# A change to a kernel

A Trainium2 kernel in raw Bass. Each change is traced through the code before it is run; then its result is given, and at the end why.

## The inputs

From the reference program:

~~~python
D_MODEL = 1024
BATCH = 1
SEQ = 256
DEPTH = 2
N_A_LAYERS = DEPTH // 2
N_B_LAYERS = DEPTH - N_A_LAYERS
POOL_WINDOWS = (2, 4, 8, 16)
N_POOL_GROUPS = len(POOL_WINDOWS)
POOL_GROUP = D_MODEL // N_POOL_GROUPS
HEAD_DIM = 64
N_HEADS = D_MODEL // HEAD_DIM
MOBA_BLOCK = 256
MOBA_TOPK = 3
Q_BLOCK = 128
NUM_BUCKETS = 32
MAX_DISTANCE = 128
D_FF = -(-8 * D_MODEL // (3 * 256)) * 256
EPS = 1e-6
DEPTH_2 = 1
F32 = jnp.float32
RMS_EPS = 1e-6
N_ATTN_HEADS = 8
ATTN_HEAD_DIM = 64
ATTN_W = N_ATTN_HEADS * ATTN_HEAD_DIM
IDX_HEADS = 16
IDX_DIM = 32
IDX_Q = IDX_HEADS * IDX_DIM
TOPK_MAX = 256
Q_BLOCK_2 = 64
N_BUCKETS = 32
RWKV_HEADS = 8
RWKV_HEAD = 64
RWKV_W = RWKV_HEADS * RWKV_HEAD
DECAY_LORA = 64
ICLR_LORA = 64
GATE_LORA = 128
RWKV_IN = 3 * RWKV_W + DECAY_LORA + ICLR_LORA + GATE_LORA
GN_EPS = 64e-5
RWKV_START = 3 * ATTN_W + IDX_Q + IDX_DIM + IDX_HEADS
N_IN = RWKV_START + RWKV_IN + 2 * D_MODEL
N_EXPERTS = 64
N_GROUPS = 8
TOPK_GROUPS = 4
MOE_TOPK = 8
def setup_inputs(seed=0):
    out = dict(first_inputs(seed))
    for name, value in second_inputs(seed + 1).items():
        if name != "x":
            out[name + "_2"] = value
    return out
def setup_inputs(seed=0):
    import zlib
    import numpy as np
    out = dict(_drawn_inputs(seed))
    spreads = {}
    factors = {'norm1_g_2': 2.681,
     'k_k_2': 47.576,
     'k_a_2': 4.667,
     'lnx_g_2': 30.829,
     'lnx_b_2': 23.595,
     'final_g_2': 7.565,
     'norm2_g_2': 4.289}
    for name, (base, spread) in spreads.items():
        noise = np.random.default_rng([zlib.crc32(name.encode()), seed]).standard_normal(out[name].shape)
        drawn = base * np.exp(spread * noise) if base else spread * noise
        out[name] = jnp.asarray(drawn.astype(out[name].dtype))
    for name, factor in factors.items():
        out[name] = (out[name] * factor).astype(out[name].dtype)
    return out
~~~

## The kernel

This version passes the check below. Parts that the changes do not touch are left out, as marked.

~~~python
import math
from contextlib import ExitStack
import numpy as np
import concourse.bass as bass
from concourse import mybir
F32 = mybir.dt.float32
BF16 = mybir.dt.bfloat16
F32R = mybir.dt.float32r
I32 = mybir.dt.int32
ALU = mybir.AluOpType
ACT = mybir.ActivationFunctionType
AX_XYZ = mybir.AxisListType.XYZ
AX_X = mybir.AxisListType.X
P = 128
T = 256
TB = T // P
D = 1024
KC = D // P
D_FF = 2816
FFN_CHUNKS = D_FF // P
# ... lines 21 to 36 left out
TILE = KC * P
SLOT = 3 * TILE
RING = 11
S_FFN1 = 0
S_KVQ = S_FFN1 + FFN_CHUNKS
S_O = S_KVQ + 8
S_FFN2 = S_O + 3
S_WIN = S_FFN2 + FFN_CHUNKS
# ... lines 45 to 51 stand in the diff
ADA_PLACE = [7, 8, 9, 10] + [4, 5, 6, 7, 8, 9] + [0, 1, 2, 3, 8, 9]
ADA_BEFORE = [0] * 4 + [S_KVQ] * 6 + [S_WIN] * 6
LOADS = [PLACE[:n + 1].count(PLACE[n]) + sum(p == PLACE[n] and b <= n for p, b in zip(ADA_PLACE, ADA_BEFORE)) for n in range(N_SLOTS)]
ADA_LOADS = [PLACE[:b].count(p) + ADA_PLACE[:a + 1].count(p) for a, (p, b) in enumerate(zip(ADA_PLACE, ADA_BEFORE))]
# ... lines 56 to 58 left out
GATE_UP = KC * 2 * EXPERT_FF
UNITS = 4
CAP = 64
PAIRS = EXPERTS // 2
QUADS = EXPERTS // 4
OCTET = 8
OCTETS = EXPERTS // OCTET
NOT_CHOSEN = 1024
VEC_PARTS = [("norm_mixer0", 8), ("norm_mixer1", 8), ("norm_ffn0", 8), ("norm_ffn1", 8), ("pool_scale", 8),
             ("kv_norm", 8), ("final_norm", 8), ("norm1_g", 8), ("norm2_g", 8), ("final_g", 8), ("c", 8),
             ("ada_b", 48), ("tshift_mu", 14), ("decay_w0", 4), ("iclr_a0", 4), ("k_k", 4), ("k_a", 4),
             ("r_k", 4), ("lnx_g", 4), ("lnx_b", 4)]
VEC = {}
_n = 0
for _name, _w in VEC_PARTS:
    VEC[_name] = (_n, _n + _w)
    _n += _w
N_VEC = _n
# ... lines 77 to 83 stand in the diff
    CONST[_name] = (_n, _n + _w)
    _n += _w
N_CONST = _n
def constants():
    c = np.zeros((P, N_CONST), np.float32)
    def put(name, a):
        c[:, CONST[name][0]:CONST[name][1]] = a
    put("ident", np.eye(P))
# ... lines 92 to 96 left out
    put("first", two((s // 2 == t // 2) & (s > t)))
    put("first_t", two((s // 2 == t // 2) & (s < t)))
    put("levels_t", np.concatenate([two((s // (2 * b) == t // (2 * b)) & (s // b % 2 == 0) & (t // b % 2 == 1)) for b in LEVELS], 1))
    put("eye", two(s == t))
    q = np.arange(P)[:, None]
    k = np.arange(T)[None, :]
    put("causal", np.concatenate([np.where(k <= q + P, 0.0, MASKED), np.where(k[:, :P] <= q, 0.0, MASKED)], 1))
# ... lines 104 to 110 stand in the diff
    n = np.maximum(dist, 0)
    half = BUCKETS // 2
    far = half + (np.log(np.maximum(n, half).astype(np.float32) / np.float32(half)) / np.float32(math.log(MAX_DISTANCE / half)) * half).astype(np.int32)
    bucket = np.where(n < half, n, np.minimum(far, BUCKETS - 1))
    m = np.zeros((BUCKETS + 1, 2 * T), np.float32)
    m[bucket, np.arange(2 * T)] = dist >= 0
# ... lines 117 to 122 left out
def build(nc, xT, vec, consts, selector, inv_count, pool_w, ws, ada, rel, lora, router, router_bias, experts, final_row, out):
# ... lines 124 to 126 left out
    with ExitStack() as ctx:
        def sb(name, shape, dt=F32):
            return ctx.enter_context(nc.sbuf_tensor(name, shape, dt))
        def sem(name):
            return ctx.enter_context(nc.semaphore(name))
        ring_at = -(-nc.sbuf_base // 32) * 32
        ring = sb("ring", [P, RING * SLOT])
# ... lines 134 to 136 left out
        vecs = sb("vecs", [P, N_VEC])
        con = sb("con", [P, N_CONST])
# ... lines 139 to 143 left out
        mod = sb("mod", [P, 48])
        scale1 = sb("scale1", [P, KC])
        scale2 = sb("scale2", [P, KC])
        relw = sb("relw", [BUCKETS + 1, HEADS_1 + HEADS_2])
        banks = ctx.enter_context(nc.psum_tensor("banks", [P, 8, 512], F32))
        B = [banks[:, i, :] for i in range(8)]
        def view(lo, *dims, base=scr):
            n = int(np.prod(dims))
            v = base[:, lo:lo + n]
            if len(dims) == 2:
                return v.rearrange("p (a b) -> p a b", a=dims[0])
            if len(dims) == 3:
                return v.rearrange("p (a b c) -> p a b c", a=dims[0], b=dims[1])
            return v
# ... lines 158 to 163 left out
        def cst(name):
            return con[:, CONST[name][0]:CONST[name][1]]
# ... lines 166 to 188 left out
        hq_hi = slot_lo[PLACE[S_KVQ + 1]][:, 0:KC * T].rearrange("p (c t) -> p c t", c=KC)
        hq_lo = rounded("hq_lo", scr_at + 4 * 2048, KC * T).rearrange("p (c t) -> p c t", c=KC)
        v_hi = [rounded(f"v_hi{q}", scr_at + 4 * at, 2 * TILE) for q, at in enumerate((6400, 10496))]
        v_lo = [rounded(f"v_lo{g}", ring_at + 4 * (SLOT * PLACE[S_KVQ] + 2 * TILE * g), 2 * TILE) for g in range(KC // 2)]
        kq_hi = [slot_lo[PLACE[S_KVQ]][:, q * TILE:(q + 1) * TILE] for q in range(3)]
        o1_hi = slot_lo[2][:, 0:KC * T].rearrange("p (c t) -> p c t", c=KC)
# ... lines 195 to 201 stand in the diff
        ikr, iw = view(6144, T), view(6400, TB, IDX_HEADS)
        zr = view(6432, ZR, T + 1)
        sig_a, sig_r = view(10032, KC, T), view(12080, KC, T)
        o2, rw = view(0, AC, T), view(1024, AC, T)
# ... lines 206 to 252 left out
        def unit(u):
            lo = (7, 9, 0, 2)[u] * SLOT
# ... lines 255 to 277 left out
        LAST = [(tb, slice(half * 512, (half + 1) * 512)) for half in range(2) for tb in range(TB)]
# ... lines 279 to 281 left out
        landed = [sem(f"weights_landed{i}") for i in range(RING)]
        w_used = sem("weights_used")
        x_loaded, vec_loaded, const_loaded, sel_loaded, pool_loaded = (sem(s) for s in ("x_loaded", "vec_loaded", "const_loaded", "sel_loaded", "pool_loaded"))
        sq_ready, ss_ready, rt_ready, h_ready, x_ready = (sem(s) for s in ("sq_ready", "ss_ready", "rt_ready", "h_ready", "x_ready"))
        ones_ready, pe_step, line_copied, line_stored, bias_loaded = (sem(s) for s in ("ones_ready", "pe_step", "line_copied", "line_stored", "bias_loaded"))
        pool_d, pool_y = sem("pool_d"), sem("pool_y")
        gu_ready, gr_ready, sig_ready, act_ready = (sem(s) for s in ("gu_ready", "gr_ready", "sig_ready", "act_ready"))
# ... lines 289 to 295 stand in the diff
        iw_turned, iw_ready = sem("iw_turned"), sem("iw_ready")
        shifted, lora_in, lora_out, decay_ready, iclr_ready = (
            sem(n) for n in ("shifted", "lora_in", "lora_out", "decay_ready", "iclr_ready"))
        DECAY_RATES, DECAY_SUMS, DECAY_POWERS = 1, 2, 3
        bonus_used, head_terms_ready, head_sums_ready, roots_ready = (sem(n) for n in ("bonus_used", "head_terms_ready", "head_sums_ready", "roots_ready"))
        KK_SQ, BONUS_IN, GN_CENTRED, GN_SQ = 1, 2, 3, 4
        KK_ROOT, GN_ROOT, GN_INVERSE = 1, 2, 3
        tilde_ready, turned, turned_used = (sem(n) for n in ("tilde_ready", "turned", "turned_used"))
        pair_ready, pair_used, level_m, level_x, x_copied, level_d, inv_ready = (
            sem(n) for n in ("pair_ready", "pair_used", "level_m", "level_x", "x_copied", "level_d", "inv_ready"))
        rhs_ready, rhs_copied, u_ready, u_copied, g_ready, state_ready, y_ready, y_copied = (
            sem(n) for n in ("rhs_ready", "rhs_copied", "u_ready", "u_copied", "g_ready", "state_ready", "y_ready", "y_copied"))
        rw_ready = sem("rw_ready")
        KK_SUM, BONUS_SUM, GN_SUM, GN_VAR, GN_FACTOR = 1, 2, 3, 4, 5
        br_ready, mixed_ready, both_ready = sem("br_ready"), sem("mixed_ready"), sem("both_ready")
        logits_ready, scores_ready, scores_turned, gates_ready, gates_turned, gates_copied, gates_stored = (
            sem(n) for n in ("logits_ready", "scores_ready", "scores_turned", "gates_ready", "gates_turned", "gates_copied", "gates_stored"))
        shared_landed, shared_gated, tok_turned, tok_hi_ready, tok_lo_ready = (sem(n) for n in ("shared_landed", "shared_gated", "tok_turned", "tok_hi_ready", "tok_lo_ready"))
        X_TURNS = 4
        mask_ready, rank_ready, beyond_ready, beyond_sum, flag_ready = (sem(n) for n in ("mask_ready", "rank_ready", "beyond_ready", "beyond_sum", "flag_ready"))
        gu_landed, down_landed = [sem(f"gu_landed{u}") for u in range(UNITS)], [sem(f"down_landed{u}") for u in range(UNITS)]
        pick_turned, spread_ready = sem("pick_turned"), sem("spread_ready")
        pick_ready, gather_ready, gather_copied = sem("pick_ready"), sem("gather_ready"), sem("gather_copied")
        pair_gu, pair_sig, pair_act, pair_turned, pair_act_t, pair_down, pair_hi, pair_lo, pair_spread = (
            sem(n) for n in ("pair_gu", "pair_sig", "pair_act", "pair_turned", "pair_act_t", "pair_down", "pair_hi", "pair_lo", "pair_spread"))
        wb_landed = [sem(f"wb_landed{u}") for u in range(UNITS)]
        ALL_DOWN = 16 * EXPERTS // UNITS
        base_scaled, base_ready, z_final_ready = (sem(n) for n in ("base_scaled", "base_ready", "z_final_ready"))
        unit_used, dense_gu, dense_sig, dense_step, dense_act = (sem(n) for n in ("unit_used", "dense_gu", "dense_sig", "dense_step", "dense_act"))
        h_hi_ready, h_lo_ready = sem("h_hi_ready"), sem("h_lo_ready")
        kvq_w_hi, kvq_w_lo, win_w_hi, win_w_lo = (sem(n) for n in ("kvq_weights_hi", "kvq_weights_lo", "win_weights_hi", "win_weights_lo"))
        gu_hi_ready, gu_lo_ready, down_hi_ready, down_lo_ready = (sem(n) for n in ("gu_hi_ready", "gu_lo_ready", "down_hi_ready", "down_lo_ready"))
        dve_step, act_step = sem("dve_step"), sem("act_step")
# ... lines 329 to 354 left out
        def tile_masks(name, lo=0, n=NCH * AC):
            a = CONST[name][0] + lo
            return con[:, a:a + CH].unsqueeze(1).broadcast_to([P, n, CH])
        H_BASE = {2: 8, 5: 24, 6: 32}
        SQ_BASE = {0: 0, 1: 4, 2: 8, 3: 12, 4: 16, 6: 20, 7: 24}
        X_BASE = {1: 0, 2: 4, 3: 8, 4: 12, 6: 16, 7: 20}
# ... lines 361 to 371 stand in the diff
            return B[5 + u % 2] if u < U_Z else PROJ_BANKS[u % 3]
        BR_GROUP = 48
# ... lines 374 to 378 left out
        def win_lo_of(i):
            if W_V <= i < W_Q:
                return v2_lo_cols[:, (i - W_V) * TILE:(i - W_V + 1) * TILE]
            place, cols = win_tile(i)
# ... lines 383 to 385 left out
        IW_AT, IDX_AT, LO_AT, LORA_AT, DECAY_AT, KK_AT, KK_SQRT_AT, EXP_AT, BONUS_AT = 3, (8, 11, 14, 17), 16, 18, 20, 30, 31, 32, 35
# ... lines 387 to 399 left out
        def _(sp):
            sp.dma_start(sel_sb[0:BUCKETS + 1, :], selector).then_inc(sel_loaded, 16)
            sp.dma_start(relw[:], rel).then_inc(sel_loaded, 16)
            sp.dma_start(vecs[:], vec).then_inc(vec_loaded, 16)
            sp.dma_start(x[:], xT).then_inc(x_loaded, 16)
            sp.dma_start(icnt, inv_count).then_inc(pool_loaded, 16)
            def load(n):
                sp.dma_start(slot(n), ws[n]).then_inc(landed[PLACE[n]], 16)
            def load_ada(a):
                p = ADA_PLACE[a]
                sp.dma_start(ring[:, p * SLOT:(p + 1) * SLOT], ada[a]).then_inc(landed[p], 16)
            load_ada(0)
# ... lines 412 to 419 stand in the diff
            sp.dma_start(bias_line, line_sb[0:heads, :].unsqueeze(1).broadcast_to([heads, SHIFTS, 2 * T])).then_inc(line_stored, 16)
            def load_after(n, signal, value):
                sp.wait_ge(signal, value)
# ... lines 423 to 441 stand in the diff
            load_after(S_FFN2 + 6, s_ready, HEADS_1 // 2)
            for n in range(S_FFN2 + 7, N_SLOTS):
                if n == S_WIN + 10:
# ... lines 445 to 459 stand in the diff
                    load_after(n, w_used, TENANT[n] + 1 if n >= S_FFN2 + RING else S_FFN2)
            def load_gate_up(u, e):
# ... lines 462 to 494 left out
            for b in range(4):
                sp.wait_ge(out_ready, b + 1)
                cols = slice(b % 2 * 512, (b % 2 + 1) * 512)
                sp.dma_start(out[:, b // 2, cols], z_final[:, b // 2, cols]).then_inc(out_done, 16)
            sp.wait_ge(out_done, 64)
        @block.gpsimd
        def _(pool):
# ... lines 502 to 513 left out
            def branch_part(k):
                cols = slice(k % 3 * TILE, (k % 3 + 1) * TILE)
# ... lines 516 to 556 left out
        def _(pe):
# ... lines 558 to 582 left out
            def ffn(base, k, done):
                clear_y()
                for i in range(2):
                    for s in range(RING + 1):
                        if s < RING:
                            w, lo, bank = gu_hi[s % 2], slot_lo[PLACE[base + s]], B[4 + s % 2]
# ... lines 589 to 596 left out
                        if s >= 1:
                            a = (s - 1) % 2
                            w, lo = down_hi[a], slot_lo[PLACE[base + s - 1]][:, 2 * TILE:]
# ... lines 600 to 607 left out
            def attention_steps(n0, q_of, k_of, v, ex, pts, o_banks, o_free):
# ... lines 609 to 624 left out
                def values(a):
# ... lines 626 to 629 left out
                    head = [slice((2 * a + p) * HEAD, (2 * a + p + 1) * HEAD) for p in range(2)]
                    for p in range(2):
                        nc.tensor.matmul(b[rows(p), 0:T], v[:, 0, head[p]], pts[:, p, 0:T], start=True, stop=False, skip_group_check=True)
                    for p in range(2):
# ... lines 634 to 678 stand in the diff
                    pe.wait_ge(proj_used, u - 2)
                elif u >= 2:
# ... lines 681 to 700 left out
            def out_products(dc, c0, c1):
                pe.wait_ge(kvq_w_lo, wo_part(dc) + 1)
                place, cols = wo_slot(dc)
# ... lines 704 to 709 left out
                if dc % 2 and c1 == KC:
# ... lines 711 to 713 left out
            scores, turn, values = attention_steps(0, lambda j: q_pair[j % 2], lambda j: k_pair[j % 2], v1, ex, pts, B[4:5], lambda n: pe.wait_ge(h_lo_ready, O1_PARTS + n))
            pairs_1 = HEADS_1 // 2
# ... lines 716 to 723 stand in the diff
                if j >= 3:
                    values(j - 3)
# ... lines 726 to 743 left out
            pe.wait_ge(res_ready, 4)
            pe.sem_inc(w_used, S_FFN2 - S_KVQ)
# ... lines 746 to 757 stand in the diff
                return mm
            def low_rank(b0, lo, src, col):
                for c in range(AC):
                    mm = nc.tensor.matmul(B[b0 + c // 2][:, c % 2 * T:c % 2 * T + T], loraw[lo, col + c * P:col + (c + 1) * P], lo_t[lo, src, :], start=True, stop=True)
                mm.then_inc(lora_out, 1)
            def indexer(n):
# ... lines 764 to 768 left out
                        mm = nc.tensor.matmul(B[r][:, cc * T:cc * T + nk], iqT[32 * r:32 * r + 32, 2 * cp + cc, qb * P:(qb + 1) * P],
                                              ikr[32 * r:32 * r + 32, 0:nk], start=True, stop=True)
# ... lines 771 to 781 stand in the diff
                        mm = nc.tensor.transpose(B[0][:, tb * IDX_HEADS:(tb + 1) * IDX_HEADS], iwT[0:IDX_HEADS, tb * P:(tb + 1) * P], ident[0:IDX_HEADS, 0:IDX_HEADS])
                    mm.then_inc(iw_turned, 1)
                if i in IDX_AT:
                    pe.wait_ge(proj_used, U_Z + W_IK + 1)
                    indexer(IDX_AT.index(i))
# ... lines 787 to 883 left out
            def level_inv_t_products(half):
                for n, lo, i, p in level_blocks(half):
                    rows, lo = half_rows(p), i * T + lo
# ... lines 887 to 960 left out
            for c in range(AC):
                for tb in range(TB):
                    at = (c * TB + tb) * 2
# ... lines 964 to 967 left out
            for c in range(AC):
                for tb in range(TB):
                    at = (c * TB + tb) * 2
# ... lines 971 to 998 left out
            for b in range(4):
                if b == 3:
                    pe.wait_ge(tok_hi_ready, 1)
                for c in range(4):
                    lo = (b // 2) * P
# ... lines 1004 to 1019 left out
            before = cst("before")
# ... lines 1021 to 1058 left out
            def octet(i, o, first=False, last=False):
                def count(each, more=0):
                    return 2 * each * i + (each * o + more)
                for k in range(4):
# ... lines 1063 to 1066 left out
                    for c in range(KC):
                        for j, u in enumerate(us):
                            at = CAP * (2 * k + j)
# ... lines 1070 to 1089 left out
                    for half in range(2):
                        for f in range(2):
                            for j, u in enumerate(us):
                                lo = GATE_UP + f * D + half * 512
# ... lines 1094 to 1122 left out
        def _(act):
# ... lines 1124 to 1144 left out
            def ffn_start(base):
                act.wait_ge(landed[PLACE[base]], 16 * LOADS[base])
                nc.scalar.activation(gu_hi[0], slot(base)[:, 0:2 * TILE], ACT.Copy).then_inc(gu_hi_ready, 1)
            def ffn(base, done):
                def first_part(dst, s, lo, hi, signal):
                    nc.scalar.activation(dst, slot(base + s)[:, lo:hi], ACT.Copy).then_inc(signal, 1)
                def split_gate_up(s, i):
                    act.wait_ge(landed[PLACE[base + s]], 16 * i + 16 * LOADS[base + s])
# ... lines 1153 to 1165 left out
            def attention_steps(n0, oT, ex, pts, o_banks):
# ... lines 1167 to 1173 left out
                def outputs(a):
                    act.wait_ge(o_ready, n0 + a + 1)
                    nc.scalar.activation(oT[:, a, :], o_banks[a % len(o_banks)][:, 0:T], ACT.Copy).then_inc(o_copied, 1)
                def turned_weights(a):
                    act.wait_ge(pt_ready, n0 + a + 1)
                    nc.scalar.activation(pts, banks[:, 2:4, 0:384], ACT.Copy).then_inc(pts_ready, 1)
# ... lines 1180 to 1182 left out
            nc.scalar.activation(csig, vecs[:, VEC["c"][0]:VEC["c"][1]], ACT.Sigmoid).then_inc(csil_ready, 1)
            load_table(ACT.Sqrt)
# ... lines 1185 to 1199 stand in the diff
                for n in range(t0, t0 + nt):
                    if n % 3 == 0:
                        act.wait_ge(landed[PLACE[S_KVQ + n // 3]], 16 * LOADS[S_KVQ + n // 3])
                lo = SLOT * PLACE[S_KVQ] + t0 * TILE
                nc.scalar.activation(dst, ring[:, lo:lo + nt * TILE], ACT.Copy).then_inc(kvq_w_hi, 1)
            first_parts(v_hi[0], 0, 2)
            norm_squares(2)
            for c in range(0, KC, 2):
# ... lines 1208 to 1216 stand in the diff
                for tb in range(TB):
                    evacuate(U_V1 + 2 * g + tb, v1[:, tb, 2 * g * P:(2 * g + 2) * P])
                if g + 2 < V_PAIRS:
                    first_parts(v_hi[g % 2], 2 * g + 4, 2)
                if g == V_PAIRS - 2:
# ... lines 1222 to 1224 left out
                    for c in range(0, KC, 2):
                        nc.scalar.activation(hq_hi[:, c:c + 2, :], hq[:, c:c + 2, :], ACT.Copy).then_inc(h_hi_ready, 1)
            def out_part(dc):
                act.wait_ge(landed[wo_slot(dc)[0]], 16 * LOADS[S_O + dc // 3])
                nc.scalar.activation(wo_hi[dc], slot(S_O + dc // 3)[:, wo_slot(dc)[1]], ACT.Copy).then_inc(kvq_w_hi, 1)
# ... lines 1230 to 1262 left out
            def first_part(dst, n, lo, hi):
                act.wait_ge(landed[PLACE[n]], 16 * LOADS[n])
                nc.scalar.activation(dst, slot(n)[:, lo:hi], ACT.Copy).then_inc(win_w_hi, 1)
            def tile_part(i):
# ... lines 1267 to 1277 stand in the diff
            dsts += [zr[:, c, 1:] for c in ZR_ORDER] + [None] * 4
            dsts += [q2[:, c, :] for c in range(AC)] + [k2[:, c, :] for c in range(AC)]
# ... lines 1280 to 1290 left out
            for i, d in enumerate(dsts):
# ... lines 1292 to 1308 left out
                if i == KK_SQRT_AT:
                    act.wait_ge(head_sums_ready, KK_SUM)
                    nc.scalar.activation(b6, banks[:, 0:2, :].rearrange("p a (b t) -> p (a b) t", b=2), ACT.Sqrt).then_inc(roots_ready, 1)
# ... lines 1312 to 1443 left out
            def last_squares(n, signal):
                tb, cols = LAST[n]
# ... lines 1446 to 1469 left out
        def _(dve):
            steps = [0]
            def then(ins):
                steps[0] += 1
                ins.then_inc(dve_step, 1)
                dve.wait_ge(dve_step, steps[0])
# ... lines 1476 to 1480 left out
            def ffn(base, done, k, weight, start, columns=None, meanwhile=None):
# ... lines 1482 to 1519 left out
                dve.wait_ge(w_used, base + FFN_CHUNKS)
                for b in range(4):
                    xb = x[:, 2 * b:2 * b + 2, :]
                    nc.vector.tensor_tensor(xb, B[b].rearrange("p (a t) -> p a t", a=2), xb, ALU.add).then_inc(x_ready, 1)
            def attention_steps(n0, bias, extra, ex, rrec):
                late, early, buffers = slice(0, T), slice(T, T + P), len(ex)
                def biased(j):
# ... lines 1527 to 1537 left out
                    nc.vector.tensor_reduce(nmax[:, j % 2, 1, :], e[:, :, early], AX_X, ALU.max, negate=True).then_inc(max_ready, 1)
                def normalized(j):
                    dve.wait_ge(exp_ready, n0 + j + 1)
                    then(nc.vector.reciprocal(rrec[:, j % 2], rsum[:, j % 2]))
                    for p in range(2):
                        for b, cols in ((0, late), (1, early)):
                            weights = ex[j % buffers][:, p, cols]
# ... lines 1545 to 1554 stand in the diff
            def attention_residual(b):
                dve.wait_ge(res_ready, b + 1)
                xb = x[:, 2 * b:2 * b + 2, :]
                nc.vector.tensor_tensor(xb, B[b].rearrange("p (a t) -> p a t", a=2), xb, ALU.add).then_inc(x_ready, 1)
# ... lines 1559 to 1565 left out
            dve.wait_ge(csil_ready, 1)
            nc.vector.tensor_tensor(csil, csig, vecs[:, VEC["c"][0]:VEC["c"][1]], ALU.mult).then_inc(csil_ready, 1)
# ... lines 1568 to 1586 left out
            def second_part(n, dst, hi, at):
                dve.wait_ge(kvq_w_hi, n + 1)
                lo = SLOT * PLACE[S_KVQ] + at
                nc.vector.tensor_tensor(dst, ring[:, lo:lo + dst.shape[-1]], hi.bitcast(F32), ALU.subtract).then_inc(kvq_w_lo, 1)
# ... lines 1591 to 1608 left out
            dve.wait_ge(rt_ready, 3)
# ... lines 1610 to 1631 left out
            def out_part(dc):
                dve.wait_ge(kvq_w_hi, wo_part(dc) + 1)
                place, cols = wo_slot(dc)
                nc.vector.tensor_tensor(slot_lo[place][:, cols], slot(S_O + dc // 3)[:, cols], wo_hi[dc].bitcast(F32), ALU.subtract).then_inc(kvq_w_lo, 1)
            biased, normalized = attention_steps(0, bias1, None, ex, rrec1)
            pairs_1 = HEADS_1 // 2
            for j in range(pairs_1 + 3):
                if 2 * j + 2 < KQ_TILES:
                    keys_queries_parts(2 * j + 2)
                if 2 <= j < pairs_1 + 2:
# ... lines 1642 to 1647 stand in the diff
                if 2 * j + 3 < KQ_TILES:
                    keys_queries_parts(2 * j + 3)
# ... lines 1650 to 1669 left out
            def both_norms_weights():
# ... lines 1671 to 1677 left out
                nc.vector.tensor_copy(both_norms, squared.unsqueeze(2).broadcast_to([P, KC, P])).then_inc(both_ready, 1)
            ffn(S_FFN2, FFN_CHUNKS, 3, "norm_ffn1", second_start, meanwhile=both_norms_weights)
            def norm_modulated(k, scale, shift, parts=None):
                dve.wait_ge(rt_ready, k + 1)
                then(nc.vector.reciprocal(rinv[:], rt[:]))
                for c in range(KC + 1):
                    if c < KC:
                        nc.vector.scalar_tensor_tensor(h[:, c, :], x[:, c, :], scale[:, c:c + 1], rinv[:], ALU.mult, ALU.mult).then_inc(dve_step, 1)
                    if c:
                        dve.wait_ge(dve_step, steps[0] + c)
                        nc.vector.tensor_scalar(h[:, c - 1, :], h[:, c - 1, :], mod[:, shift + c - 1:shift + c], None, ALU.add).then_inc(h_ready, 1)
# ... lines 1689 to 1691 left out
            def input_parts(c):
                dve.wait_ge(h_hi_ready, (IN_PARTS + c) // 2 + 1)
# ... lines 1694 to 1701 stand in the diff
            causal = cst("causal")
            parts = {1: slice(0, T), 0: slice(T, T + P)}
            then(nc.vector.memset(zr[:, :, 0:1], 0.0))
            dve.wait_ge(rt_ready, 6)
# ... lines 1706 to 1711 left out
            def token_shift(lo, hi):
                dve.wait_ge(proj_used, U_Z + W_ZR + (ZR_ORDER.index(hi - 1) + 1))
                nc.vector.tensor_tensor(zs[:, lo:hi, :], zs[:, lo:hi, :], zr[:, lo:hi, 0:T], ALU.add).then_inc(shifted, hi - lo)
# ... lines 1715 to 1792 left out
            nc.vector.copy_predicated(inv, tile_masks("first").bitcast(I32), pair_bank(0)).then_inc(pair_used, 1)
# ... lines 1794 to 1903 left out
            def build_pick(buf, e):
                by_token = rank_e[:, :, e] if isinstance(e, slice) else rank_e[:, :, bass.ds(e, OCTET)]
                slots = cst("slots").unsqueeze(1).unsqueeze(1).broadcast_to([P, TB, OCTET, CAP])
# ... lines 1907 to 1920 left out
            base = steps[0]
            def octet(i, o, last=False):
                def count(each, more=0):
                    return 2 * each * i + (each * o + more)
                for k in range(4):
# ... lines 1926 to 1938 left out
                    if last and k == 3:
# ... lines 1940 to 1943 left out
                        for half in range(2):
                            dve.wait_ge(pair_down, count(8, 2 * k + half + 1))
                            cols = slice(half * 512, (half + 1) * 512)
# ... lines 1947 to 1971 left out
            with dve.If(overflow > 0):
# ... lines 1973 to 1984 left out
                for n, (tb, cols) in enumerate(LAST):
                    nc.vector.tensor_tensor(out_gated[:, cols], LAST_BANK[n], gate_all[:, cols], ALU.mult).then_inc(dense_step, 1)
                    dve.wait_ge(dense_step, 4 * EXPERTS + (2 * n + 1))
                    nc.vector.tensor_tensor(z[:, tb, cols], z[:, tb, cols], out_gated[:, cols], ALU.add).then_inc(dense_step, 1)
# ... lines 1989 to 1992 left out
            for tb in range(TB):
                dve.wait_ge(rt_ready, 7 + tb + 1)
                then(nc.vector.reciprocal(inverse[:, tb:tb + 1], root[:, tb:tb + 1]))
                for half in range(2):
                    cols = slice(half * 512, (half + 1) * 512)
                    dve.wait_ge(z_final_ready, 2 * half + tb + 1)
                    nc.vector.tensor_scalar(z_final[:, tb, cols], z_final[:, tb, cols], inverse[:, tb:tb + 1], None, ALU.mult).then_inc(out_ready, 1)
# ... lines 2000 to 2015 left out
def columns(v):
    return np.asarray(v).reshape(-1, P).T
def layout(i):
    i = {k: np.asarray(v) for k, v in i.items()}
    vecs = {"norm_mixer0": i["norm_mixer"][0], "norm_mixer1": i["norm_mixer"][1], "norm_ffn0": i["norm_ffn"][0],
            "norm_ffn1": i["norm_ffn"][1], "pool_scale": i["pool_scale"][0], "kv_norm": i["kv_norm"], "final_norm": i["final_norm"],
            "norm1_g": i["norm1_g_2"][0], "norm2_g": i["norm2_g_2"][0], "final_g": i["final_g_2"], "c": i["c_2"][0], "ada_b": i["ada_b_2"][0],
            "tshift_mu": i["tshift_mu_2"][0], "decay_w0": i["decay_w0_2"][0], "iclr_a0": i["iclr_a0_2"][0], "k_k": i["k_k_2"][0], "k_a": i["k_a_2"][0],
# ... lines 2024 to 2030 stand in the diff
    zr, ga, gr = w_in[:, o + 560:o + 560 + ZR * P], w_in[:, o + 560 + ZR * P:o + 560 + ZR * P + D], w_in[:, o + 560 + ZR * P + D:]
    zr = zr.reshape(D, ZR, P)[:, ZR_ORDER, :].reshape(D, ZR * P)
    iw_tile = np.concatenate([iw, np.zeros((D, P - IDX_HEADS), np.float32)], 1)
    win = np.concatenate([iw_tile, iq, ik, ik, ik, ik, zr, w_in[:, 2 * a:3 * a], w_in[:, 0:2 * a], ga, gr], 1)
    br = [*half_tiles(i["w_attn_br_2"][0]), *half_tiles(i["w_rwkv_br_2"][0]), *tiles_of(i["w_out_2"][0])]
    ws = np.concatenate([ffn_slots(i["w_gate_up"][0], i["w_down"][0]), slots_of(kvq), slots_of(tiles_of(i["w_o"][0])), ffn_slots(i["w_gate_up"][1], i["w_down"][1]),
# ... lines 2037 to 2071 left out
~~~

## The check

Each version is built for the chip and then run in the instruction-level simulator with its race detector on. The run must end, and the outputs must be finite and agree with the reference within bounds. A version can fail by a data race, a semaphore race, a deadlock, NaN or inf, wrong values, a read of memory that it has not written, or a refusal by the build. The simulator fills memory that was never written with NaN and refuses most reads of bytes that still belong to an earlier tile. The race detector takes semaphore waits and drains, with what follows from them, as order. Queue order serves between TensorE's matmuls and transposes, except in the row-tile case below; on another engine it does not order a compute instruction's write after an earlier compute instruction's read, whatever the distance. It also counts as data races, when nothing orders them, two engines on one PSUM bank and 32-partition quadrant, reads included; two matmuls from different row tiles of one tiling mode into one bank and quadrant; and two Pool instructions in which different Q7 cores both read or both write the same 16 partitions, the cores being counted from each operand's start partition. A wait on an engine's compute instruction covers its earlier compute instructions. Most reads of SBUF or PSUM bytes last written under another tensor's name are refused, padding included.

## Change 1, to the kernel above

~~~diff
--- before.py
+++ after.py
@@ -45,7 +45,8 @@
 S_BR = S_WIN + 16
 N_SLOTS = S_BR + 6
 MODS, MOD_COLS = 16, 384
-WAVES = (range(0, 4), range(4, 10), range(10, 16))
+LANES = 32
+MOD_GROUPS = (range(0, 4), range(4, 7), range(7, 10), range(10, 14), range(14, 16))
 FROM_THREE = [3, 4, 5, 6, 7, 0, 1, 2, 8, 9, 10]
 PLACE = [n % RING for n in range(S_FFN2)] + 2 * FROM_THREE
 PLACE += [5, 6, 7, 8, 9, 10, 0, 1, 2, 3, 10, 0, 1, 2, 3, 10] + [10, 0, 1, 4, 2, 3]
@@ -77,7 +78,7 @@
 LEVELS = [2, 4, 8, 16, 32]
 CONST_PARTS = [("ident", 128), ("headones", 128), ("strict_t", 64), ("upto_t", 64), ("first", 64), ("first_t", 64),
                ("levels_t", 64 * len(LEVELS)), ("eye", 64), ("causal", 384),
-               ("before", 128), ("slots", CAP), ("slot_of", 1), ("quarters", 1)]
+               ("before", 128), ("slots", CAP), ("slot_of", 1), ("lane", LANES)]
 CONST = {}
 _n = 0
 for _name, _w in CONST_PARTS:
@@ -104,7 +105,7 @@
     put("before", np.arange(P)[:, None] < np.arange(P)[None, :])
     put("slots", np.broadcast_to(np.arange(CAP) - NOT_CHOSEN, (P, CAP)))
     put("slot_of", (np.arange(P) % CAP - NOT_CHOSEN)[:, None])
-    put("quarters", (np.arange(P) % 32 == 0)[:, None])
+    put("lane", np.arange(P)[:, None] % LANES == np.arange(LANES)[None, :])
     return c
 def bias_selector():
     dist = 255 - np.arange(2 * T)
@@ -195,7 +196,6 @@
         o1_lo = rounded("o1_lo", scr_at + 4 * 10496, KC * T).rearrange("p (c t) -> p c t", c=KC)
         wo_hi = [rounded(f"wo_hi{dc}", scr_at + 4 * at, TILE) for dc, at in enumerate((0, 4352, 1024, 12544, 8448, 13568, 9472, 0))]
         csil, csig = small[:, 64:72], small[:, 28:36]
-        mod_rows = [view(at * SLOT, 6, MOD_COLS, base=ring) for at in (6, 10, 10)]
         line_sb, sel_sb = view(13952, 2 * T), view(0, 2 * T)
         both_norms, squared = view(9984, KC, P), small[:, 40:48]
         q2, k2, v2, iqT = view(2048, AC, T), view(3072, AC, T), view(4096, TB, ATTN_W), view(5120, AC, T)
@@ -289,7 +289,7 @@
         proj_ready, proj_used, res_ready = sem("proj_ready"), sem("proj_used"), sem("res_ready")
         s_ready, s_used, max_ready, exp_ready, p_ready, pt_ready, pts_ready, o_ready, o_copied = (
             sem(s) for s in ("s_ready", "s_used", "max_ready", "exp_ready", "p_ready", "pt_ready", "pts_ready", "o_ready", "o_copied"))
-        csil_ready, ada_used, mod_copied, mod_turned, mod_ready = (sem(s) for s in ("csil_ready", "ada_weights_used", "mod_copied", "mod_turned", "mod_ready"))
+        csil_ready, ada_used, mod_ready = (sem(s) for s in ("csil_ready", "ada_weights_used", "mod_ready"))
         out_ready, out_done, rows_loaded, shared_done = (sem(s) for s in ("out_ready", "out_done", "rows_loaded", "shared_done"))
         bias2_lora_loaded, router_loaded = sem("bias2_lora_loaded"), sem("router_loaded")
         idx_ready, relu_ready, relu_used = sem("idx_ready"), sem("relu_ready"), sem("relu_used")
@@ -361,11 +361,10 @@
         H_PARTS = {1: 0, 3: 4 * KC}
         KV_PARTS, HQ_PARTS, O1_PARTS, IN_PARTS = KC, 2 * KC, 3 * KC, 5 * KC
         O2_PARTS, RW_PARTS, MIXED_PARTS = 6 * KC, 6 * KC + AC, 7 * KC
-        MOD_BANK = [0, 1, 4, 5] + [4, 7, 0, 1, 2, 3] + [4, 5, 0, 1, 2, 3]
-        TURN_BANK = (7, 7, 6)
-        def mod_columns(wave):
-            return B[TURN_BANK[wave]][:, MOD_COLS:MOD_COLS + 3 * len(WAVES[wave])]
-        PROJ_BANKS = [B[4], B[5], B[7]]
+        MOD_BANKS = (B[7], B[4], B[7], B[4], B[3])
+        def mod_lanes(g):
+            return MOD_BANKS[g][:, 0:3 * LANES * len(MOD_GROUPS[g])]
+        PROJ_BANKS = [B[5], B[7], B[4]]
         U_V1, U_K1 = 0, 8
         U_Z = 24
         def proj_bank(u):
@@ -412,8 +411,8 @@
             load_ada(1)
             sp.dma_start(poolw, pool_w).then_inc(pool_loaded, 16)
             load_ada(2)
+            load_ada(3)
             load(0)
-            load_ada(3)
             sp.wait_ge(line_copied, 1)
             heads = HEADS_1 + HEADS_2
             sp.dma_start(con[:], consts).then_inc(const_loaded, 16)
@@ -423,19 +422,18 @@
                 load(n)
             def tile_done(n):
                 return U_K1 + n + 1
-            for n in range(1, 6):
+            for n in range(1, 7):
                 load(n)
-            load_after(6, mod_turned, 1)
             for n in range(7, RING):
                 load_after(n, ada_used, n - 6)
             for n in range(RING, S_KVQ + 4):
                 load_after(n, w_used, n - RING + 1)
-            for a in WAVES[1]:
+            for a in (*MOD_GROUPS[1], *MOD_GROUPS[2]):
                 sp.wait_ge(w_used, S_KVQ - RING + ADA_PLACE[a] + 1)
                 load_ada(a)
-            for a, n in zip(WAVES[1], (*range(S_KVQ + 4, S_KVQ + 8), S_O, S_O + 1)):
+            for a, n in zip((*MOD_GROUPS[1], *MOD_GROUPS[2]), (*range(S_KVQ + 4, S_KVQ + 8), S_O, S_O + 1)):
                 load_after(n, ada_used, a + 1)
-            load_after(S_O + 2, mod_turned, 2)
+            load(S_O + 2)
             for n in range(5):
                 load_after(S_FFN2 + n, proj_ready, tile_done(3 + 3 * n))
             load(S_FFN2 + 5)
@@ -445,15 +443,13 @@
                     sp.wait_ge(w_used, S_WIN + 4)
                     sp.dma_start(loraw, lora).then_inc(bias2_lora_loaded, 16)
                     load_toeplitz(sp, bias2, HEADS_1, HEADS_2, bias2_lora_loaded)
-                    sp.wait_ge(mod_ready, 3)
+                    sp.wait_ge(mod_ready, 5)
                     with nc.allow_non_contiguous_dma(reason="one column a chunk"):
                         sp.dma_start(gate_row.rearrange("a (c p) -> p (a c)", p=P), mod[:, 40:48]).then_inc(rows_loaded, 16)
                 if n == S_WIN + 3:
-                    for a in WAVES[2]:
+                    for a in (*MOD_GROUPS[3], *MOD_GROUPS[4]):
                         sp.wait_ge(w_used, S_FFN2 + RING + FROM_THREE.index(ADA_PLACE[a]) + 1)
                         load_ada(a)
-                if n in (S_WIN + 5, S_WIN + 15):
-                    sp.wait_ge(mod_turned, 3)
                 if S_WIN + 3 <= n < S_WIN + 10 and PLACE[n] in ADA_PLACE[10:]:
                     load_after(n, ada_used, 11 + ADA_PLACE[10:].index(PLACE[n]))
                 else:
@@ -634,45 +630,41 @@
                         mm = nc.tensor.matmul(b[rows(p), P:T], v[:, 1, head[p]], pts[:, p, T:T + P], start=False, stop=True, skip_group_check=True)
                     mm.then_inc(o_ready, 1)
                 return scores, turn, values
-            def modulation(a):
-                p = ADA_PLACE[a]
-                pe.wait_ge(landed[p], 16 * ADA_LOADS[a])
-                for c in range(KC):
-                    r = 32 * (c % 4)
-                    mm = nc.tensor.matmul(B[MOD_BANK[a]][r:r + 32, 0:MOD_COLS], csil[:, c:c + 1].broadcast_to([P, 32]), ring[:, p * SLOT + c * MOD_COLS:p * SLOT + (c + 1) * MOD_COLS],
-                                          start=(c < 4), stop=(c >= 4), skip_group_check=True, tile_position=(0, r))
-                mm.then_inc(ada_used, 1)
-            def turn_modulation(wave):
-                pe.wait_ge(mod_copied, (2, 5, 7)[wave])
-                for t in range(3 * len(WAVES[wave])):
-                    mm = nc.tensor.matmul(mod_columns(wave)[:, t:t + 1], mod_rows[wave][:, t // 3, t % 3 * P:(t % 3 + 1) * P], cst("quarters"), start=True, stop=True, skip_group_check=True)
-                mm.then_inc(mod_turned, 1)
+            def modulation(g, c0, c1):
+                slots = MOD_GROUPS[g]
+                n = LANES * 3 * len(slots)
+                chunk = 4 * n
+                lo = ADA_PLACE[slots[0]] * SLOT
+                for c in range(c0, c1):
+                    first, last = c * chunk // SLOT, ((c + 1) * chunk - 1) // SLOT
+                    for a in slots[first:last + 1]:
+                        pe.wait_ge(landed[ADA_PLACE[a]], 16 * ADA_LOADS[a])
+                    for r in range(4):
+                        mm = nc.tensor.matmul(mod_lanes(g)[LANES * r:LANES * (r + 1), :], csil[:, c:c + 1].broadcast_to([P, LANES]), ring[:, lo + c * chunk + r * n:lo + c * chunk + (r + 1) * n],
+                                              start=(c == 0), stop=(c == KC - 1), skip_group_check=True, tile_position=(0, LANES * r))
+                    if (c + 1) * chunk // SLOT > first:
+                        mm.then_inc(ada_used, 1)
             pe.wait_ge(ones_ready, 1)
             pe.wait_ge(sel_loaded, 32)
             nc.tensor.matmul(B[7][0:HEADS_1 + HEADS_2, :], relw[:], sel_sb[0:BUCKETS + 1, :], start=True, stop=True).then_inc(pe_step, 1)
             norm_sum(0)
             pe.wait_ge(csil_ready, 2)
-            for a in WAVES[0][:3]:
-                modulation(a)
+            pe.wait_ge(line_copied, 1)
+            modulation(0, 0, KC)
             pe.wait_ge(pool_loaded, 32)
-            pe.wait_ge(mod_copied, 1)
             for g in range(4):
                 pe.wait_ge(pool_d, g + 1)
                 for e in range(2):
                     for c in range(2):
                         mm = nc.tensor.matmul(B[g][:, e * T:(e + 1) * T], poolw[:, g, c, e * P:(e + 1) * P], h[:, 2 * g + c, :], start=(c == 0), stop=(c == 1))
                 mm.then_inc(pool_y, 1)
-            modulation(WAVES[0][3])
-            pe.wait_ge(const_loaded, 16)
-            pe.wait_ge(line_copied, 1)
-            turn_modulation(0)
             norm_sum(1)
             ffn(S_FFN1, 1, 0)
-            modulation(4)
+            modulation(1, 0, 3)
             norm_sum(2)
+            modulation(1, 3, KC)
             pe.wait_ge(mod_ready, 1)
-            for a in WAVES[1][1:]:
-                modulation(a)
+            modulation(2, 0, KC)
             def proj_three(u, stationary, moving, ready=None, n=T):
                 bank = proj_bank(u)
                 if u >= U_Z:
@@ -716,8 +708,8 @@
             for j in range(pairs_1 + 3):
                 if j < pairs_1:
                     key_query_tile(2 * j)
-                if j == 1:
-                    turn_modulation(1)
+                if j == 3:
+                    pe.wait_ge(mod_ready, 2)
                 if 1 <= j <= pairs_1:
                     keys_queries_ready(j - 1)
                     scores(j - 1)
@@ -746,12 +738,12 @@
             norm_sum(3)
             ffn(S_FFN2, 3, FFN_CHUNKS)
             pe.wait_ge(both_ready, 1)
-            modulation(10)
+            modulation(3, 0, 2)
             norm_sum(4, B[7], lambda c: both_norms[:, c, :])
-            modulation(11)
+            modulation(3, 2, 4)
             norm_sum(4)
-            for a in WAVES[2][2:]:
-                modulation(a)
+            modulation(3, 4, KC)
+            modulation(4, 0, KC)
             def head_sums(src, b0):
                 for c in range(AC):
                     mm = nc.tensor.matmul(B[b0 + c // 2][:, c % 2 * T:c % 2 * T + T], headones, src[:, c, :], start=True, stop=True)
@@ -771,11 +763,10 @@
                 mm.then_inc(idx_ready, 1)
             u = U_Z
             for i in range(48):
-                if i == 0:
-                    pe.wait_ge(mod_copied, 6)
-                if i == IW_AT - 1:
-                    pe.wait_ge(rt_ready, 6)
-                    turn_modulation(2)
+                if i == 2:
+                    pe.wait_ge(mod_ready, 4)
+                if i == IDX_AT[0]:
+                    pe.wait_ge(mod_ready, 5)
                 if i == IW_AT:
                     pe.wait_ge(proj_used, U_Z + W_IW + 1)
                     for tb in range(TB):
@@ -1185,15 +1176,8 @@
             act.wait_ge(pe_step, 1)
             nc.scalar.activation(line_sb[0:HEADS_1 + HEADS_2, :], B[7][0:HEADS_1 + HEADS_2, :], ACT.Copy).then_inc(line_copied, 1)
             norm_squares(0)
-            def copy_modulation(a, b0, n):
-                act.wait_ge(ada_used, a + n)
-                wave = next(w for w in range(3) if a in WAVES[w])
-                k = a - WAVES[wave][0]
-                nc.scalar.activation(mod_rows[wave][:, k:k + n, :], banks[:, b0:b0 + n, 0:MOD_COLS], ACT.Copy).then_inc(mod_copied, 1)
-            copy_modulation(0, 0, 2)
             act.wait_ge(pool_d, 4)
             ffn_start(S_FFN1)
-            copy_modulation(2, 4, 2)
             norm_squares(1, "norm_ffn0")
             ffn(S_FFN1, 0)
             def first_parts(dst, t0, nt):
@@ -1208,9 +1192,6 @@
                 act.wait_ge(h_ready, H_BASE[2] + c + 2)
                 nc.scalar.activation(kv_hi[:, c:c + 2, :], h[:, c:c + 2, :], ACT.Copy).then_inc(h_hi_ready, 1)
             first_parts(v_hi[1], 2, 2)
-            copy_modulation(4, 4, 1)
-            copy_modulation(5, 7, 1)
-            copy_modulation(6, 0, 4)
             def keys_queries_parts(n):
                 first_parts(kq_hi[n % 3], KC + n, 1)
             for g in range(V_PAIRS):
@@ -1267,11 +1248,9 @@
                 first_part(win_hi_of(i), S_WIN + i // 3, i % 3 * TILE, (i % 3 + 1) * TILE)
             for i in range(3):
                 tile_part(i)
-            copy_modulation(10, 4, 2)
             for c in range(0, KC, 2):
                 act.wait_ge(h_ready, H_BASE[5] + c + 2)
                 nc.scalar.activation(in_hi[:, c:c + 2, :], h[:, c:c + 2, :], ACT.Copy).then_inc(h_hi_ready, 1)
-            copy_modulation(12, 0, 4)
             act.wait_ge(ss_ready, 6)
             nc.scalar.activation(rt[:], B[6][:, 0:T], ACT.Sqrt, scale=1.0 / D, bias=eps).then_inc(rt_ready, 1)
             dsts = [iwT] + [iqT[:, c, :] for c in range(AC)] + [ikr]
@@ -1545,10 +1524,14 @@
                             ins = nc.vector.tensor_scalar(weights, weights, rrec[:, j % 2, b, p:p + 1], None, ALU.mult)
                     ins.then_inc(p_ready, 1)
                 return biased, normalized
-            def add_modulation(wave):
-                dve.wait_ge(mod_turned, wave + 1)
-                cols = slice(3 * WAVES[wave][0], 3 * (WAVES[wave][-1] + 1))
-                nc.vector.tensor_tensor(mod[:, cols], mod_columns(wave), vecs[:, VEC["ada_b"][0] + cols.start:VEC["ada_b"][0] + cols.stop], ALU.add).then_inc(mod_ready, 1)
+            def add_modulation(g):
+                dve.wait_ge(ada_used, MOD_GROUPS[g][-1] + 1)
+                cols = slice(3 * MOD_GROUPS[g][0], 3 * (MOD_GROUPS[g][-1] + 1))
+                n = cols.stop - cols.start
+                lanes = mod_lanes(g).rearrange("p (t l) -> p t l", l=LANES)
+                then(nc.vector.tensor_tensor(lanes, lanes, cst("lane").unsqueeze(1).broadcast_to([P, n, LANES]), ALU.mult))
+                then(nc.vector.tensor_reduce(mod[:, cols], lanes, AX_X, ALU.add))
+                nc.vector.tensor_tensor(mod[:, cols], mod[:, cols], vecs[:, VEC["ada_b"][0] + cols.start:VEC["ada_b"][0] + cols.stop], ALU.add).then_inc(mod_ready, 1)
             def scale_columns(dst, col, g, waves):
                 dve.wait_ge(mod_ready, waves)
                 then(nc.vector.scalar_tensor_tensor(dst[:], mod[:, col:col + 8], 1.0, vecs[:, VEC[g][0]:VEC[g][1]], ALU.add, ALU.mult))
@@ -1642,6 +1625,7 @@
                     normalized(j - 2)
                 if j == 1:
                     add_modulation(1)
+                    add_modulation(2)
                     dve.wait_ge(bias_loaded, 16 * P // SHIFTS)
                 if 1 <= j <= pairs_1:
                     biased(j - 1)
@@ -1694,8 +1678,9 @@
                 nc.vector.tensor_tensor(in_lo[:, c:c + 2, :], h[:, c:c + 2, :], in_hi[:, c:c + 2, :].bitcast(F32), ALU.subtract).then_inc(h_lo_ready, 2)
             norm_modulated(4, scale1, 0, parts=input_parts)
             input_parts(KC - 2)
-            add_modulation(2)
-            scale_columns(scale2, 32, "norm2_g", 3)
+            add_modulation(3)
+            add_modulation(4)
+            scale_columns(scale2, 32, "norm2_g", 4)
             dve.wait_ge(iw_turned, 1)
             nc.vector.tensor_scalar(iw, B[0][:, 0:TB * IDX_HEADS].rearrange("p (a h) -> p a h", a=TB), IDX_HEADS ** -0.5 * IDX_DIM ** -0.5, None, ALU.mult).then_inc(iw_ready, 1)
             dve.wait_ge(iw_ready, 1)
@@ -2024,7 +2009,8 @@
             "r_k": i["r_k_2"][0].reshape(-1), "lnx_g": i["lnx_g_2"][0], "lnx_b": i["lnx_b_2"][0]}
     w_kv, w_in = i["w_kv"], i["w_in_2"][0]
     kvq = [*tiles_of(w_kv[:, D:]), *(t for kq in zip(tiles_of(w_kv[:, :D]), tiles_of(i["w_q"][0])) for t in kq)]
-    ada = i["ada_w_2"][0].reshape(KC, P, MODS, MOD_COLS).transpose(2, 1, 0, 3).reshape(MODS, P, SLOT)
+    ada_tiles = i["ada_w_2"][0].reshape(KC, P, 6 * KC, 4, LANES).transpose(1, 0, 3, 2, 4)
+    ada = np.concatenate([ada_tiles[:, :, :, 3 * g[0]:3 * (g[-1] + 1)].reshape(P, len(g), SLOT).transpose(1, 0, 2) for g in MOD_GROUPS], 0)
     a = ATTN_W
     o = 3 * a
     iq, ik, iw = w_in[:, o:o + 512], w_in[:, o + 512:o + 544], w_in[:, o + 544:o + 560]
~~~

### Trace

1. The hunks, in order.
- Tables: `WAVES` becomes `LANES = 32` and `MOD_GROUPS` of sizes 4, 3, 3, 4, 2.
- `CONST`: the one-column `quarters` becomes the 32-column `lane`.
- `mod_rows` (ring slots 6 and 10) goes, with `mod_copied` and `mod_turned`.
- Banks: groups in B7, B4, B7, B4, B3; `PROJ_BANKS` becomes B5, B7, B4.
- SP: load order, with the `mod_turned` waits dropped; `load(S_O + 2)` has no wait; `mod_ready` 3 becomes 5.
- PE: new `modulation(g, c0, c1)`; the turns are gone; waits on `mod_copied`, `const_loaded`, `rt_ready` removed; waits on `mod_ready` added.
- ACT: `copy_modulation` removed.
- DVE: `add_modulation` masks and reduces in PSUM.
- Host: `ada` relaid.

2. Do the new chunks fit slots and banks? `n = LANES * 3 * len(slots)` is 384, 288, 288, 384, 192 fp32, each within one bank. `chunk = 4 * n` is 1536, 1152, 1152, 1536, 768, and eight chunks make 12288, 9216, 9216, 12288, 6144, which are 4, 3, 3, 4, 2 slots of 3072. `ADA_PLACE` gives each group contiguous places: 7-10, 4-6, 7-9, 0-3, 8-9.

3. Does `ada_used` rise once per slot, after its last read? Four slots: it rises at c=1, 3, 5, 7. Three: c=2 covers 2304..3455, waits for slots 0 and 1, and 3456//3072 = 1 > 0 increments; c=5 and c=7 follow. Two: c=3 and c=7. The total is 16, and `MOD_GROUPS[g][-1] + 1` gives 4, 7, 10, 14, 16.

4. Values. Host `reshape(KC, P, 6*KC, 4, LANES).transpose(1, 0, 3, 2, 4)` gives [P, chunk, r, tile, lane], matching the offset `lo + c*chunk + r*n`. Quadrant r holds column 32r+l of tile t at free position 32t+l. The mask keeps l = p % 32, so the sum over l is `mod[p, t]`. The values agree.

5. Are the matmul groups legal? Each r writes its own 32-partition quadrant with `start` at c=0. The Trainium skill's PSUM page has `first_mm` clear only the bank and quadrants written, so four open groups in one bank do not clear each other. The intervening `norm_sum` uses B6 or B7, while groups 1 and 3 sit in B4.

6. Are the DVE operands legal? The first op takes one PSUM input and one SBUF input and writes fp32 PSUM. The reduce takes [P, 3len, 32] to [P, 3len]. `then` waits stand between dependent ops, and the last increments `mod_ready` to 1..5.

7. B7 and B4 early. B7 holds the bias line first; `pe.wait_ge(line_copied, 1)` precedes `modulation(0, 0, KC)`. Group 2 returns to B7 after `pe.wait_ge(mod_ready, 1)`. Group 1 enters B4 after the FFN, whose last down product required the reads of B4. The first `values` goes to B4 at j=3, behind `mod_ready` 2. DVE reaches both additions at its j=1, before any need of PE's j=3, so there is no cycle.

8. Banks late. i=0 uses B5, i=1 B7, i=2 B4. B4 waits for `mod_ready` 4. B3 is next printed as written by `indexer` at i=8, behind `mod_ready` 5. DVE makes both additions right after `input_parts`, so neither wait depends on later PE work. B7 at i=1 was last the `norm_sum(4, B[7], ...)` bank; the projection inputs come from the normalized h, which needs that root.

9. Does removing `pe.wait_ge(rt_ready, 6)` expose B6? ACT reads B6 before its evacuation loop; PE waits on `proj_used` at i=3, a later ACT signal, so later B6 writes are covered.

10. SP. Does `load(S_O + 2)`, place 10, overwrite slot 21 early? The preceding `load_after` waits for `ada_used` 10, and PE reaches that after all of `ffn(S_FFN1, ...)`. Closed. Slot 6 and the `S_WIN + 5`, `S_WIN + 15` waits protected only `mod_rows`. Loads 7-10 wait for `ada_used` 1-4.

11. Counts. `scale_columns(scale2, 32, ..., 4)` needs columns 32-39, and group 3 holds 30-41. `mod[:, 40:48]` needs groups 3 and 4, hence 5. Scale1's call is left out; if it keeps a count of 2, columns 0-20 are covered.

12. Who orders the constants? SP does `sp.dma_start(con[:], consts).then_inc(const_loaded, 16)` after `line_copied`. The old PE did `pe.wait_ge(const_loaded, 16)` before `turn_modulation(0)`, and DVE followed through `mod_turned`. DVE now reads `cst("lane")` after `dve.wait_ge(ada_used, 4)`. `ada_used` 4 comes from PE matmuls that wait for ada DMAs, `csil_ready` and `line_copied`.

13. Could those waits imply `con` landed? The ada loads are issued before `con`, on other semaphores. The DMA page says completion is not FIFO per issuing engine and that the ordering a kernel author has is the completion semaphore. So nothing printed orders the `con` write before DVE's read. PE's later reads of `ident` and `headones` lose their printed wait as well.

14. Could an unprinted line close it? DVE lines 1568 to 1586, near the likely call of `add_modulation(0)`, are left out and may hold a `const_loaded` wait. The change adds none, and the only printed `const_loaded` wait is removed. Before the change DVE's first printed use of `con` is the late `causal`.

15. Space: `con` grows 124 bytes per partition; the total cannot be formed.

16. Weighing. Layout, counts, banks and slots close. What remains is the read of `cst("lane")` against the `con` DMA, unordered on every printed path. It would be reported as a data race at the first modulation addition, unless an unprinted DVE wait covers it. The forecast is a data race, with moderate confidence.

Verdict before the run: it fails with a data race (chance of passing: 36 in 100).

### Result

The version failed with a data race.

~~~text
RaceCondition: Single-core race (core 0)
READ(con) without proper synchronization with prior op WRITE(con) that updates const_loaded to 16, but this READ only waited on const_loaded >= 0. The prior op is SDMA packets on HWDGE queue of SP (qSPDynamicHW) engines 0,1,2,3,4,5,6,7,8,9,10,11,12,13,14,15 (#11 on engine 0).
Prior Instruction I-135 :  SP DMACopy wait:S[line_copied]>=1 out=[dt.float32@con_set:[[1505, 128], [1, 1505]]] in=[dt.float32@consts_set:[[1505, 128], [1, 1505]]] queue=qSPDynamicHW mode=Copy oob_is_err=True cce_op=AluOpType.bypass single_packet=False ant_dge_precooked=True  update:S[const_loaded]+=16
Current Instruction I-11094 : DVE TensorTensor wait:S[ada_weights_used]>=4 out=[dt.float32@banks_set+3584:[[4096, 128], [1, 384]]] in=[dt.float32@banks_set+3584:[[4096, 128], [1, 384]], dt.float32@con_set+1473:[[1505, 128], [0, 12], [1, 32]]] op=AluOpType.mult  update:S[dve_step]++1
~~~

## Trying a fix

Steps 12 and 13 found it: the prior write is the `con` DMA updating `const_loaded`; I-11094 reads the `lane` columns after only `ada_weights_used` >= 4. DVE needs `const_loaded` >= 16 in `add_modulation`; `mod_ready` 1 then orders PE's later `ident` and `headones` reads.

~~~diff
--- before.py
+++ after.py
@@ -1526,4 +1526,5 @@
                 return biased, normalized
             def add_modulation(g):
+                dve.wait_ge(const_loaded, 16)
                 dve.wait_ge(ada_used, MOD_GROUPS[g][-1] + 1)
                 cols = slice(3 * MOD_GROUPS[g][0], 3 * (MOD_GROUPS[g][-1] + 1))
~~~

The wait puts the full DMA completion before the first `lane` read, and PE's wait on `mod_ready` 1 carries it to the attention. The DMA depends only on `line_copied`, which DVE does not hold up, so no cycle arises; no count or space changes. The remaining risk is a second fault hidden by the first, in a left-out bank use, `scale_columns` count or another reader of `con`. Chance of passing: 77 in 100.

The patched version passed the check.

The pass confirms that the wait removes the race; it was not run on a chip. It cures the fault and keeps the whole change; the first addition needs the `con` data in any case. For groups 1 to 4 it adds no order. PE could wait before `modulation(0, 0, KC)` instead. That DVE does not hold up `line_copied` is a guess: PE first waits for `ones_ready`, whose increment is left out. The new wait still adds no cycle, because `ada_used` 4, for which DVE waits at the same place, already comes after PE's wait for `line_copied`.

## Why change 1 failed

The deciding rule comes from the message and from the Trainium skill's DMA page: landed data is known only by the full completion count. Before the change, PE waited for that count ahead of `turn_modulation(0)`, and DVE inherited it through `mod_turned`. The change removes both that wait and `mod_turned`, so a chip could read an unlanded mask. The 32 matmuls of group 0 give the transfer some time, but nothing printed bounds how long it takes.

The trace in hindsight. The forecast was right, and the trace reached it by the true cause; steps 12 and 13 decided it.

Recounted: 31 added columns are 124 bytes; `ada_used` totals 16; place 10 held slot 21; i = 0, 1, 2 give B5, B7, B4.

The result settles the doubt of step 14: no unprinted DVE wait covered the read. Steps 7 and 11 leaned partly on left-out lines, the FFN body and the `scale1` call. The patched version's pass supports the bank, slot and layout steps in the simulator only.

To carry over. When a change adds or moves a read of DMA-loaded data, or deletes a wait that such a read relied on, trace each such read back to the full count of the DMA's own completion semaphore, directly or through another engine, because counts from loads issued earlier on the same queue do not cover it.
